# A change to a kernel

A Trainium2 kernel in raw Bass. Each change is traced through the code before it is run; then its result is given, and at the end why.

## The inputs

From the reference program:

~~~python
D_MODEL = 1024
BATCH = 1
SEQ = 512
DEPTH = 2
HEAD_DIM = 64
MOBA_HEADS = 8
SB_HEADS = 8
MOBA_WIDTH = MOBA_HEADS * HEAD_DIM
SB_WIDTH = SB_HEADS * HEAD_DIM
ATTN_IN = 3 * (MOBA_WIDTH + SB_WIDTH)
ATTN_OUT = MOBA_WIDTH + SB_WIDTH
MOBA_BLOCK = 256
MOBA_TOPK = 3
MOBA_Q_CHUNK = 32
SB_Q_BLOCK = 128
ROPE_THETA = 500000.0
ROPE_DIMS = HEAD_DIM // 4
GDN_HEADS = 8
GDN_HEAD_DIM = 128
GDN_WIDTH = GDN_HEADS * GDN_HEAD_DIM
GDN_IN = 4 * GDN_WIDTH + 2 * GDN_HEADS
GDN_CONV = 4
GDN_CHUNK = 64
FFN_HIDDEN = -(-8 * D_MODEL // (3 * 256)) * 256
N_EVEN = (DEPTH + 1) // 2
N_ODD = DEPTH // 2
EPS = 1e-6
GRID_W = 64
CTX_LEN = 256
N_GROUPS = 4
GROUP_W = D_MODEL // N_GROUPS
A_HEADS = GROUP_W // HEAD_DIM
A_KV_HEADS = A_HEADS // 2
A_WINDOW = 128
BLK = 128
CONV_CH = GROUP_W
CONV_K = 31
C_HEADS = GROUP_W // HEAD_DIM
C_QK_DIM = HEAD_DIM // 2
C_V_DIM = HEAD_DIM
D_HEADS = GROUP_W // HEAD_DIM
NA_KH = 8
NA_KW = 16
FFN_HIDDEN_2 = -(-8 * D_MODEL // (3 * 256)) * 256
def setup_inputs(seed=0):
    out = dict(first_inputs(seed))
    for name, value in second_inputs(seed + 1).items():
        if name != "x":
            out[name + "_2"] = value
    return out
def setup_inputs(seed=0):
    import zlib
    import numpy as np
    out = dict(_drawn_inputs(seed))
    spreads = {}
    factors = {'norm_mix_g': 2.925,
     'gdn_norm_g': 5.172,
     'attn_sink_2': 8.0,
     'conv_b_2': 8.0,
     'conv_ln_g_2': 3.568,
     'conv_ln_b_2': 21.39,
     'diff_lq1_2': 8.0,
     'diff_lk1_2': 8.0,
     'diff_lq2_2': 8.0,
     'diff_lk2_2': 8.0,
     'diff_subln_g_2': 4.237,
     'na_rpb_2': 44.154,
     'norm_ffn_g': 3.169}
    for name, (base, spread) in spreads.items():
        noise = np.random.default_rng([zlib.crc32(name.encode()), seed]).standard_normal(out[name].shape)
        drawn = base * np.exp(spread * noise) if base else spread * noise
        out[name] = jnp.asarray(drawn.astype(out[name].dtype))
    for name, factor in factors.items():
        out[name] = (out[name] * factor).astype(out[name].dtype)
    return out
~~~

## The kernel

This version passes the check below. Parts that the changes do not touch are left out, as marked.

~~~python
from contextlib import ExitStack
import numpy as np
# ... lines 3 to 8 stand in the diff
AX_X = mybir.AxisListType.X
P = 128
D = 1024
DC = D // P
T = 512
TC = 256
TA = T + TC
NT = T // P
F = 2816
FC = F // P
EPS = 1e-6
NEG = -1e30
# ... lines 21 to 27 stand in the diff
PI_A, PI_B = 6.28125, 0.0019350051879882812
PI_C = TWO_PI - PI_A - PI_B
ROUND = 12582912.0
CONST = {}
_at = 0
for _name, _w in [("ident", P), ("ones", P), ("tri", P), ("negtri", P), ("negones", P), ("perm_a1", P),
# ... lines 34 to 40 left out
for _name, _w in [("c1", DC), ("c2", 2 * DC), ("ada_b", 4 * 48), ("mix_g", 4 * DC), ("ffn_g", 4 * DC),
                  ("fin_g", 2 * DC), ("gconv", 4 * GC), ("gnorm", 1), ("alog", GH), ("dtb", GH),
                  ("sink", 2 * 4), ("cw", 2 * 2 * 31), ("cb", 2 * 2), ("lng", 2 * 2), ("lnb", 2 * 2),
                  ("lq", 2 * 4 * 32), ("subg", 2), ("rpb", 2 * 4 * 15)]:
# ... lines 45 to 76 stand in the diff
            return ctx.enter_context(nc.sbuf_tensor(name, shape, dt))
        def sem(name):
# ... lines 79 to 93 stand in the diff
            return CN[:, a:a + w]
        def par(name):
            a, w = PARAM[name]
            return PR[:, a:a + w]
        ident, ones = const("ident"), const("ones")
        loaded = sem("loaded")
        tile_loaded = [sem(f"tile_loaded{s}") for s in range(SLOTS)]
        tile_done = sem("tile_done")
        evac_done = sem("evac_done")
# ... lines 103 to 109 left out
        def sig(name):
            if name not in scratch:
                scratch[name] = sem(name)
            return scratch[name]
        class Chain:
            def __init__(self, eng, s):
                self.eng, self.s, self.n = eng, s, 0
            def __call__(self, ins):
                ins.then_inc(self.s, 1)
                self.n = self.n + 1
                self.eng.wait_ge(self.s, self.n)
        def over_tiles(eng, n, body, chain=None, g0=0):
            rounds = n // SLOTS
            if rounds > 1:
                base = chain.n if chain else 0
                per = 0
                with eng.Fori(0, rounds) as i:
                    if chain:
                        per = body.steps * SLOTS
                        chain.n = i * per + base
                    for u in range(SLOTS):
                        body(i * SLOTS + u, u, i)
                if chain:
                    chain.n = base + per * rounds
            else:
                for i in range(rounds):
                    for u in range(SLOTS):
                        body(i * SLOTS + u, u, i)
            for u in range(n - rounds * SLOTS):
                body(rounds * SLOTS + u, u, rounds)
        def over_pairs(eng, n, first, second, chain=None, steps=0):
            base = chain.n if chain else 0
            with eng.Fori(0, n // 2) as i:
                if chain:
                    chain.n = i * (2 * steps) + base
                for v in range(2):
                    first(i * 2 + v, v, i)
                    second(i * 2 + v, v, i)
            if chain:
                chain.n = base + steps * n
        class Phase:
            def __init__(self):
                self.n = 0
            def end(self, eng):
                self.n += 1
                eng.drain().then_inc(phase_done, 1)
                eng.wait_ge(phase_done, 4 * self.n)
        BASE = {}
        def base(who, name, count):
            key = (who, name)
            at = BASE.get(key, 0)
            BASE[key] = at + count
            return at
        SEG1 = [(0, T)]
        SEG2 = [(0, T), (T, TC)]
        def wait_tile(pe, name, u, i):
            g = G0[name] + u
            pe.wait_ge(tile_loaded[g % SLOTS], (i + g // SLOTS + 1) * 16)
            return g % SLOTS
        def pe_feature_tiles(pe, name, src, segs, n, first=0, chunks=2, nb=None):
            e0 = E0[name] + first
            nb = nb or 4 // len(segs)
            W = 4096 // nb
            def body(t, u, i):
                slot = wait_tile(pe, name, u + first, i)
                pe.wait_ge(evac_done, t + (e0 - nb + 1))
                buf = (u + first) % nb
                for j in range(chunks):
                    for s, (c0, w) in enumerate(segs):
                        o = buf * W + j * W // 2 + s * 512
                        for k in range(DC):
                            mm = pe.matmul(PS[:, o:o + w], ring[:, slot, k * 256 + j * P:k * 256 + (j + 1) * P],
                                           src[:, k, c0:c0 + w], start=k == 0, stop=k == DC - 1)
                mm.then_inc(tile_done, 1)
            over_tiles(pe, n, body)
        def act_copy_tiles(act, name, dst, segs, n, first=0, chunks=2, nb=None):
            g0 = G0[name] + first
            nb = nb or 4 // len(segs)
            W = 4096 // nb
            width = sum(w for _, w in segs)
            def body(t, u, i):
                act.wait_ge(tile_done, t + (g0 + 1))
                buf = (u + first) % nb
                act.activation(dst[:, bass.ds((t + first) * 2, chunks), 0:width],
                               PS[:, buf * W:buf * W + W].rearrange("p (j c) -> p j c", j=2)[:, 0:chunks, 0:width],
                               ACT.Copy).then_inc(evac_done, 1)
            over_tiles(act, n, body)
        def pe_token_tiles(pe, name, tokens, n, first, cols=256, nb=4):
            e0 = E0[name] + first
            W = 4096 // nb
            for t in range(n):
                slot = wait_tile(pe, name, first + t, 0)
                pe.wait_ge(evac_done, e0 + t - nb + 1)
# ... lines 203 to 207 left out
                mm.then_inc(tile_done, 1)
        def act_token_tiles(act, name, dst, tokens, n, first, cols=256, nb=4, col0=0):
            g0 = G0[name] + first
            W = 4096 // nb
            A = tokens // P
            for t in range(n):
                act.wait_ge(tile_done, g0 + t + 1)
                o = (first + t) % nb * W
                act.activation(dst[:, :, col0 + t * 256:col0 + t * 256 + cols],
                               PS[:, o:o + A * 256].rearrange("p (a c) -> p a c", a=A)[:, :, 0:cols],
                               ACT.Copy).then_inc(evac_done, 1)
        def dve_residual_tiles(dve, name, gate, segs, n):
            g0 = G0[name]
            nb = 4 // len(segs)
            W = 4096 // nb
            def body(t, u, i):
                dve.wait_ge(tile_done, t + (g0 + 1))
                buf = u % nb
                for j in range(2):
                    for s, (c0, w) in enumerate(segs):
                        o = buf * W + j * W // 2 + s * 512
                        m = t * 2 + j
                        ins = dve.scalar_tensor_tensor(
                            out=X[:, bass.ds(m, 1), c0:c0 + w], in0=PS[:, o:o + w].rearrange("p (a c) -> p a c", a=1),
                            scalar=gate[:, bass.ds(m, 1), s], in1=X[:, bass.ds(m, 1), c0:c0 + w],
# ... lines 233 to 324 stand in the diff
        def ada_steps(layer):
            return len(vectors(layer)) * DC - 1
        def dve_ada_tile(dve, layer, name, u, i, buf, chain, apart=4):
            g = G0[name] + u
            dve.wait_ge(tile_loaded[g % SLOTS], (i + g // SLOTS + 1) * 16)
            if g >= apart or not isinstance(i, int):
                dve.wait_ge(tile_done, i * SLOTS + (g - apart + 1))
# ... lines 332 to 345 left out
        def pe_ada_tile(pe, layer, n, buf):
            pe.wait_ge(sig("ada_weighted"), n + (ada_base(layer) + 1))
            for j in range(2):
                for v in range(len(vectors(layer))):
                    mm = pe.matmul(ADA_PS[:, bass.ds(n * 2 + j, 1), v], ACC[:, buf, v, j * P:(j + 1) * P], ones[:, 0:1],
                                   start=True, stop=True)
            mm.then_inc(tile_done, 1)
        def pe_ada0(pe):
            over_tiles(pe, ADA // 2, lambda t, u, i: pe_ada_tile(pe, 0, t, u % 2))
        def dve_ada0(dve, chain):
            def tile(u, i):
                dve_ada_tile(dve, 0, "ada0", u, i, u % 2, chain, apart=2)
            for u in range(SLOTS):
                tile(u, 0)
            base, per = chain.n, SLOTS * ada_steps(0)
# ... lines 361 to 366 left out
        def pe_attn_in(pe):
            e0 = E0["attn_in"]
            def features(m, v, i):
                slot = wait_tile(pe, "attn_in", 2 * v, i)
                pe.wait_ge(evac_done, m + (e0 - 1))
# ... lines 372 to 376 left out
                mm.then_inc(tile_done, 1)
            over_pairs(pe, 8, features, lambda m, v, i: pe_ada_tile(pe, 0, m + ADA // 2, v))
            for m in range(8, 12):
                slot = wait_tile(pe, "attn_in", 2 * m, 0)
                pe.wait_ge(evac_done, e0 + m - 1)
# ... lines 382 to 386 left out
                mm.then_inc(tile_done, 1)
                pe_ada_tile(pe, 0, m + ADA // 2, m % 2)
        def act_attn_in(act):
            g0 = G0["attn_in"]
            def features(m, v, i):
                act.wait_ge(tile_done, i * 4 + (g0 + 2 * v + 1))
                act.activation(QK1[:, bass.ds(m * 2, 2), :],
                               PS[:, v * 1024:(v + 1) * 1024].rearrange("p (j c) -> p j c", j=2),
                               ACT.Copy).then_inc(evac_done, 1)
            over_pairs(act, 8, features, lambda m, v, i: None)
            for m in range(8, 12):
                act.wait_ge(tile_done, g0 + 2 * m + 1)
                act.activation(V1[:, :, (m - 8) * 256:(m - 7) * 256],
                               PS[:, (m % 2) * 1024:(m % 2 + 1) * 1024].rearrange("p (a c) -> p a c", a=NT),
                               ACT.Copy).then_inc(evac_done, 1)
        def dve_attn_in(dve, chain):
            over_pairs(dve, 12, lambda m, v, i: dve_ada_tile(dve, 0, "attn_in", 2 * v + 1, i, v, chain),
                       lambda m, v, i: None, chain, ada_steps(0))
            dve_ada_end(dve, 0, "attn_in", chain)
        def dve_ada_end(dve, layer, name, chain, tiles=ADA):
            mod = MOD[:, layer % 2, :, :]
            n = 2 * tiles
            dve.wait_ge(tile_done, G0[name] + COUNT[name])
            bias = par("ada_b").rearrange("p (l n) -> p l n", l=4)[:, layer, :]
            for v in range(len(vectors(layer))):
                chain(dve.tensor_tensor(mod[:, 0:n, v], ADA_PS[:, 0:n, v], bias[:, 0:n], ALU.add))
                for which, row in ((0, DC), (1, 4 * DC)):
                    if row < n:
                        g = par("mix_g" if which == 0 else "ffn_g").rearrange("p (l k) -> p l k", l=4)[:, layer, :]
                        dve.scalar_tensor_tensor(out=GAIN[:, which, :, v], in0=mod[:, row:row + DC, v], scalar=1.0,
                                                 in1=g, op0=ALU.add, op1=ALU.mult)
        SQ = [WORK[:, 0:TA], WORK[:, TA:2 * TA]]
        RSTD = WORK[:, 2 * TA:3 * TA]
        def act_norm(act, segs, chain, shift=None):
            width = sum(w for _, w in segs)
            b_mm = base("act", "norm_summed", DC)
            b_h = base("act", "norm_scaled", DC)
            for k in range(DC):
                if k >= 2:
                    act.wait_ge(sig("norm_summed"), b_mm + k - 1)
                act.activation(SQ[k % 2][:, 0:width], X[:, k, 0:width], ACT.Square).then_inc(sig("norm_squared"), 1)
            act.wait_ge(sig("norm_summed"), b_mm + DC)
            chain(act.activation(RSTD[:, 0:width], PS[:, 0:width], ACT.Ln, scale=1.0 / D, bias=SM[:, 0:1]))
            act.activation(RSTD[:, 0:width], RSTD[:, 0:width], ACT.Exp, scale=-0.5).then_inc(sig("norm_rstd"), 1)
            for k in range(DC):
                act.wait_ge(sig("norm_scaled"), b_h + k + 1)
                if shift is not None:
                    for s, (c0, w) in enumerate(segs):
                        act.activation(H[:, k, c0:c0 + w], H[:, k, c0:c0 + w], ACT.Identity, bias=shift[:, k, s:s + 1])
        def pe_norm(pe, segs):
            b = base("pe", "norm_squared", DC)
            for k in range(DC):
                pe.wait_ge(sig("norm_squared"), b + k + 1)
                for c0, w in segs:
                    mm = pe.matmul(PS[:, c0:c0 + w], ones, SQ[k % 2][:, c0:c0 + w], start=k == 0, stop=k == DC - 1)
                mm.then_inc(sig("norm_summed"), 1)
        def dve_norm(dve, segs, gain):
            b = base("dve", "norm_rstd", 1)
            dve.wait_ge(sig("norm_rstd"), b + 1)
            for k in range(DC):
                for s, (c0, w) in enumerate(segs):
                    ins = dve.scalar_tensor_tensor(out=H[:, k, c0:c0 + w], in0=X[:, k, c0:c0 + w],
                                                   scalar=gain[:, k, s:s + 1], in1=RSTD[:, c0:c0 + w],
                                                   op0=ALU.mult, op1=ALU.mult)
                ins.then_inc(sig("norm_scaled"), 1)
# ... lines 452 to 459 left out
        def pe_attention(pe, jobs):
# ... lines 461 to 494 left out
            per = len(jobs[0]["q"])
# ... lines 496 to 504 left out
        def dve_attention(dve, jobs, chain):
# ... lines 506 to 510 left out
            def score_part(s):
                n, m = maps[s]
                job = jobs[n]
                per = len(job["q"])
# ... lines 515 to 517 left out
                if s >= bufs:
                    dve.wait_ge(sig("turned"), b_t + (s - bufs) // per + 1)
# ... lines 520 to 523 left out
                        ins = dve.tensor_scalar(S[:, o:o + w], src, job["scale"], None, ALU.mult)
                    else:
                        ins = dve.scalar_tensor_tensor(out=S[:, o:o + w], in0=src, scalar=job["scale"], in1=mask,
                                                       op0=ALU.mult, op1=ALU.add)
# ... lines 528 to 539 left out
            def weight_part(s):
# ... lines 541 to 549 left out
                if m == 1:
                    chain(dve.tensor_scalar(inv, inv, job["neg_lam"], None, ALU.mult))
                    dve.scalar_tensor_tensor(out=S[:, 0:nk], in0=S[:, 0:nk], scalar=inv,
                                             in1=S_SB[(s - 1) % bufs][:, 0:nk], op0=ALU.mult,
                                             op1=ALU.add).then_inc(sig("weights_ready"), 1)
# ... lines 555 to 751 left out
        CONV_IN = [WORK[:, n * 1030:n * 1030 + 1030].rearrange("p (j t) -> p j t", j=2) for n in range(2)]
# ... lines 753 to 768 left out
            def body(t, u, i):
                act.wait_ge(tile_done, t + (g0 + 1))
                act.wait_ge(sig("convolved"), t + (b + 7))
                act.activation(CONV_IN[u % 2][:, :, 3:3 + T], PS[:, (u % 4) * 1024:(u % 4 + 1) * 1024]
                               .rearrange("p (j c) -> p j c", j=2), ACT.Copy).then_inc(evac_done, 1)
                act.wait_ge(sig("convolved"), t + (b + 9))
                act.activation(GQ[:, bass.ds(t * 2, 2), :], CONV_OUT[u % 2].rearrange("p (j c) -> p j c", j=2),
                               ACT.Silu).then_inc(sig("conv_silu"), 1)
# ... lines 777 to 812 left out
            pe_feature_tiles(pe, "gdn_in", H, SEG1, 12)
            pe_feature_tiles(pe, "gdn_in", H, SEG1, 4, first=12)
            slot = wait_tile(pe, "gdn_in", 16, 0)
# ... lines 816 to 1209 left out
        def act_conv_norm(act, layer, chain):
# ... lines 1211 to 1220 left out
            act.activation(YR[:, 0:w], YR[:, 0:w], ACT.Exp, scale=-0.5).then_inc(sig("y_rstd"), 1)
            act.wait_ge(sig("y_normed"), bn + 1)
            act.activation(H[:, 2:4, 0:w], H[:, 2:4, 0:w], ACT.Silu)
        def dve_conv_norm(dve, layer, chain):
# ... lines 1225 to 1236 left out
            dve.wait_ge(sig("y_rstd"), b2 + 1)
# ... lines 1238 to 1252 left out
            dve.tensor_reduce(SM[:, 40:42], LTMP, AX_X, ALU.add).then_inc(sig("lam_sums"), 1)
# ... lines 1254 to 1260 left out
        def act_lambda(act):
            b = base("act", "lam_sums", 1)
            act.wait_ge(sig("lam_sums"), b + 1)
            act.activation(SM[:, 40:42], SM[:, 40:42], ACT.Exp).then_inc(sig("lam_exps"), 1)
        SLOTN = 14
        BT = WORK[:, 6 * TA:6 * TA + 4 * SLOTN * 64].rearrange("p (h s c) -> p h s c", h=4, s=SLOTN)
# ... lines 1267 to 1277 left out
        def dve_bias(dve, l):
            b = base("dve", "bias_ready", 8)
            for rnd in range(8):
                dve.wait_ge(sig("bias_ready"), b + rnd + 1)
                src = PS[:, rnd * 512:rnd * 512 + 448].rearrange("p (c h s) -> p h s c", c=8, h=4)
# ... lines 1283 to 1286 left out
        def mixer_jobs(layer):
# ... lines 1288 to 1291 left out
            for h in range(4):
# ... lines 1293 to 1296 left out
                for i in qtiles:
                    q = Q2[r, QA + h % 2, i * P:(i + 1) * P]
                    if i < NT:
                        lo, hi = max(i - 1, 0), min(i + 1, NT - 1)
# ... lines 1301 to 1314 left out
            for h in range(4):
                r = slice((h % 2) * 64, (h % 2) * 64 + 64)
                vs = lambda a: V2[:, a, 256 + h * 64:256 + h * 64 + 64]
                for i in qtiles:
                    q = Q2[r, QD + h // 2, i * P:(i + 1) * P]
                    kv = lambda a, b: Q2[r, KD + h // 2, a:b]
                    if i < NT:
                        ks = [(0, kv(0, T)), (512, kv(T, TA))]
                        bias = BT[:, h, 6 - 2 * i:14 - 2 * i, :].rearrange("p s c -> p (s c)")
# ... lines 1324 to 1344 left out
        def act_sub_norm(act, layer, chain):
            w = T if layer == LAST else TA
            b = base("act", "heads_summed", 2)
            for n in range(2):
                act.activation(WORK[:, n * TA:n * TA + w], H[:, 4 + n, 0:w], ACT.Square).then_inc(sig("heads_squared"), 1)
            for n in range(2):
# ... lines 1351 to 1353 left out
                act.activation(R, R, ACT.Exp, scale=-0.5).then_inc(sig("heads_rstd"), 1)
# ... lines 1355 to 1362 left out
        def dve_sub_norm(dve, layer, chain):
# ... lines 1364 to 1367 left out
            for n in range(2):
                dve.wait_ge(sig("heads_rstd"), b + n + 1)
                dve.scalar_tensor_tensor(out=H[:, 4 + n, 0:w], in0=H[:, 4 + n, 0:w], scalar=SM[:, 43:44],
                                         in1=WORK[:, (2 + n) * TA:(2 + n) * TA + w], op0=ALU.mult, op1=ALU.mult)
        block = ctx.enter_context(nc.Block())
        @block.sync
        def _(sp):
            sp.dma_start(PR[:, :], params).then_inc(loaded, 16)
            sp.dma_start(CN[:, :], consts).then_inc(loaded, 16)
# ... lines 1377 to 1389 stand in the diff
                    for u in range(SLOTS):
                        load(u, u, 0)
                    rounds = n // SLOTS
                    with sp.Fori(1, rounds) as i:
                        for u in range(SLOTS):
                            load(i * SLOTS + u, u, i)
                else:
                    over_tiles(sp, n, load)
            sp.wait_ge(sig("out_normed"), 1)
            sp.dma_start(outT, H[:, :, 0:T]).then_inc(stored, 16)
            sp.wait_ge(stored, 16)
        @block.tensor
        def _(pe):
# ... lines 1403 to 1405 left out
            for layer in range(4):
# ... lines 1407 to 1421 left out
                    pe_feature_tiles(pe, "attn_out", H, SEG1, 4)
# ... lines 1423 to 1434 left out
                    pe_feature_tiles(pe, "gdn_out", H, SEG1, 4)
                else:
# ... lines 1437 to 1445 left out
                    pe_attention(pe, doubles)
                    ph.end(pe)
                    pe_sub_norm(pe, layer)
# ... lines 1449 to 1460 stand in the diff
        @block.scalar
        def _(act):
# ... lines 1463 to 1465 left out
            act.activation(SC[:, :], PR[:, 0:3 * DC], ACT.Exp, scale=-1.0).then_inc(sig("c_exp"), 1)
            act.drain().then_inc(evac_done, 8)
            ph.end(act)
            for layer in range(4):
# ... lines 1470 to 1472 left out
                mod = MOD[:, layer % 2, :, :]
                act_norm(act, SEG2 if layer >= 2 else SEG1, chain, mod[:, 0:DC, :])
                ph.end(act)
                if layer == 0:
# ... lines 1477 to 1482 left out
                    act.activation(SIN1, SIN1, ACT.Copy, scale=const("sign")).then_inc(sig("angles_done"), 1)
# ... lines 1484 to 1500 left out
                else:
# ... lines 1502 to 1511 left out
                    act_attention(act, doubles, chain)
                    ph.end(act)
# ... lines 1514 to 1524 stand in the diff
        @block.vector
        def _(dve):
            ph = Phase()
            chain = Chain(dve, dve_chain)
            dve.memset(SM[:, 0:1], EPS)
            dve.memset(SM[:, 1:2], 1.0)
            dve.memset(SM[:, 2:3], P * EPS)
            dve.wait_ge(loaded, 64)
            dve.wait_ge(sig("c_exp"), 1)
            chain(dve.tensor_scalar(SC[:, :], SC[:, :], 1.0, None, ALU.add))
# ... lines 1535 to 1537 left out
            for layer in range(4):
                segs = SEG1 if layer < 2 or layer == LAST else SEG2
                if layer == 0:
                    dve_ada0(dve, chain)
                    ph.end(dve)
                mod = MOD[:, layer % 2, :, :]
                dve_norm(dve, SEG2 if layer >= 2 else SEG1, GAIN[:, 0, :, :])
                ph.end(dve)
                if layer == 0:
                    dve_angles(dve, chain)
                    dve_attn_in(dve, chain)
                    ph.end(dve)
                    dve.wait_ge(sig("angles_done"), 1)
# ... lines 1551 to 1556 left out
                    dve_residual_tiles(dve, "attn_out", mod[:, 2 * DC:3 * DC, :], SEG1, 4)
# ... lines 1558 to 1569 left out
                    dve_residual_tiles(dve, "gdn_out", mod[:, 2 * DC:3 * DC, :], SEG1, 4)
                else:
# ... lines 1572 to 1580 left out
                    dve_attention(dve, doubles, chain)
                    ph.end(dve)
                    dve_sub_norm(dve, layer, chain)
# ... lines 1584 to 1595 stand in the diff
                        chain(dve.tensor_copy(SM[:, 44:45], SM[:, 0:1]))
                        for k in range(DC):
                            ins = dve.tensor_copy(X[:, k, 0:T], H[:, k, 0:T])
# ... lines 1599 to 1602 left out
        def _(pool):
            ph = Phase()
            ph.end(pool)
            for layer in range(4):
# ... lines 1607 to 1613 left out
                elif layer == 1:
# ... lines 1615 to 1618 left out
                        ph.end(pool)
                        ph.end(pool)
                    ph.end(pool)
# ... lines 1622 to 1628 stand in the diff
def constants():
    c = np.zeros((P, CONST_W), np.float32)
    def put(name, v):
        a, w = CONST[name]
        c[:v.shape[0], a:a + w] = v
    i, j = np.arange(P)[:, None], np.arange(P)[None, :]
    put("ident", np.eye(P))
    put("ones", np.ones((P, P)))
# ... lines 1637 to 1671 left out
def axial_tables():
    out = np.zeros((P, 4, T), np.float32)
    t = np.arange(T)
    row, col = (t // 64).astype(np.float32), (t % 64).astype(np.float32)
# ... lines 1676 to 1685 left out
def column_tiles(w):
    n = w.shape[1] // 256
    return w.reshape(DC, P, n, 256).transpose(2, 1, 0, 3).reshape(n, P, TILE)
def padded(w, width=256):
    return np.pad(w, ((0, 0), (0, width - w.shape[1])))
def up_tiles(gate, up):
# ... lines 1692 to 1698 stand in the diff
def weight_tiles(i):
    w, d = [], []
    ada = [column_tiles(i["ada_w"][0]), column_tiles(i["ada_w"][1]), column_tiles(i["w_ada_2"][0]), column_tiles(i["w_ada_2"][1])]
    for layer in range(4):
        if layer < 2:
            if layer == 0:
                w.append(ada[0][:ADA // 2])
# ... lines 1706 to 1716 left out
        else:
# ... lines 1718 to 1723 left out
            up = up_tiles(i["w_gate_2"][l], i["w_up_2"][l])
# ... lines 1725 to 1727 left out
def parameters(i):
# ... lines 1729 to 1732 left out
    def cols(v):
# ... lines 1734 to 1755 left out
def kernel(**inputs):
# ... lines 1757 to 1767 left out
    args = [nc.dram_tensor(name, a.shape, mybir.dt.from_np(a.dtype), kind="ExternalInput").ap() for name, a in arrays.items()]
    args.append(nc.dram_tensor("outT", (P, DC, T), F32, kind="ExternalOutput").ap())
# ... lines 1770 to 1773 left out
~~~

## The check

Each version is built for the chip and then run in the instruction-level simulator with its race detector on. The run must end, and the outputs must be finite and agree with the reference within bounds. A version can fail by a data race, a semaphore race, a deadlock, NaN or inf, wrong values, a read of memory that it has not written, or a refusal by the build. The simulator fills memory that was never written with NaN and refuses most reads of bytes that still belong to an earlier tile.

## Change 1, to the kernel above

~~~diff
--- before.py
+++ after.py
@@ -3,6 +3,7 @@
 import concourse.bass as bass
 from concourse import mybir
 F32 = mybir.dt.float32
+F32R = mybir.dt.float32r
 I32 = mybir.dt.int32
 ALU = mybir.AluOpType
 ACT = mybir.ActivationFunctionType
@@ -21,7 +22,8 @@
 ADA = 24
 SLOTS = 4
 TILE = DC * 256
-DOWN = FC // 2 * P
+UP = FC // 2
+DOWN = UP * P
 GH = 8
 GC = 24
 TWO_PI = 2 * np.pi
@@ -45,32 +47,38 @@
     PARAM[_name] = (_at, _w)
     _at += _w
 PARAM_W = _at
+def passes(layer):
+    return [(0, 0, T), (1, T, TC)] if layer == 2 else [(0, 0, T)]
 def linear_plan():
     plan = []
     for layer in range(4):
         if layer == 0:
-            plan += [("ada0", "w", ADA // 2), ("attn_in", "w", ADA), ("attn_out", "w", 4)]
+            plan += [("ada0", "w", ADA // 2, 0, 1, None), ("attn_in", "w", ADA, 12, 1, None), ("attn_out", "w", 4, 4, 1, None)]
         elif layer == 1:
-            plan += [("gdn_in", "w", 17), ("gdn_out", "w", 4)]
+            plan += [("gdn_in", "w", 17, 17, 1, None), ("gdn_out", "w", 4, 4, 1, None)]
         else:
-            plan += [(f"in{layer}", "w", 11), (f"out{layer}", "w", 4)]
-        plan += [(f"up{layer}", "w", FC + (ADA if layer < 3 else 0)), (f"down{layer}", "d", 2 * DC)]
+            plan += [(f"in{layer}", "w", 11, 11, 1, None), (f"out{layer}", "w", 4, 4, 1, None)]
+        for s, _, _ in passes(layer):
+            for half in range(2):
+                up, down = f"up{layer}{s}{half}", f"down{layer}{s}{half}"
+                if s == 0:
+                    plan.append((up, "w", UP + (0 if layer == 3 else UP if half == 0 else ADA - UP), UP, 1, None))
+                    plan.append((down, "d", DC, DC, 1, None))
+                else:
+                    plan.append((up, "w", UP, UP, 2, f"up{layer}0{half}"))
+                    plan.append((down, "d", DC, DC, 1, f"down{layer}0{half}"))
     return plan
-def results(name, kind, n):
-    if name == "ada0":
-        return 0
-    return n // 2 if kind == "d" or name == "attn_in" else FC if name.startswith("up") else n
 def build_program(nc, w_tiles, d_tiles, xT, ctxT, positions, consts, params, rope_tables, outT):
-    COUNT = {name: n for name, _, n in linear_plan()}
+    COUNT = {step[0]: step[2] for step in linear_plan()}
     G0, E0, at, read = {}, {}, 0, 8
     FROM = {}
     seen = {"w": 0, "d": 0}
-    for name, kind, n in linear_plan():
-        G0[name], FROM[name] = at, seen[kind]
+    for name, kind, n, filled, _, again in linear_plan():
+        G0[name], FROM[name] = at, FROM[again] if again else seen[kind]
         E0[name] = read
         at += n
-        read += results(name, kind, n)
-        seen[kind] += n
+        read += filled
+        seen[kind] += 0 if again else n
     ctx = ExitStack()
     with ctx:
         def sb(name, shape, dt=F32):
@@ -79,15 +87,32 @@
             return ctx.enter_context(nc.semaphore(name))
         ring = sb("ring", [P, SLOTS, TILE])
         X = sb("X", [P, DC, TA])
-        H = sb("H", [P, DC, TA])
-        BIG = sb("BIG", [P, FC * TA])
-        WORK = sb("WORK", [P, 9216])
         CN = sb("CN", [P, CONST_W])
         PR = sb("PR", [P, PARAM_W])
         MOD = sb("MOD", [P, 2, 48, 2])
         GAIN = sb("GAIN", [P, 2, DC, 2])
         SC = sb("SC", [P, 3 * DC])
         SM = sb("SM", [P, 64])
+        ACC = sb("ACC", [P, 2, 2, 256])
+        with ExitStack() as mixer:
+            def part(name, shape, dt=F32):
+                return mixer.enter_context(nc.sbuf_tensor(name, shape, dt))
+            H = part("H", [P, DC, TA])
+            BIG = part("BIG", [P, FC * TA])
+            WORK = part("WORK", [P, 9216])
+        with ExitStack() as ffn:
+            def part(name, shape, dt=F32R):
+                return ffn.enter_context(nc.sbuf_tensor(name, shape, dt))
+            H_HI, H_LO = part("H_HI", [P, DC, T]), part("H_LO", [P, DC, T])
+            W_HI, W_LO = part("W_HI", [P, 2, TILE]), part("W_LO", [P, 2, TILE])
+            GATED = part("GATED", [P, 2, T], F32)
+            HIDDEN = part("HIDDEN", [P, 2, T], F32)
+            with ExitStack() as hidden:
+                HID_HI = hidden.enter_context(nc.sbuf_tensor("HID_HI", [P, UP, T], F32R))
+                HID_LO = hidden.enter_context(nc.sbuf_tensor("HID_LO", [P, UP, T], F32R))
+            NORMED = part("NORMED", [P, DC, T], F32)
+            FFN_SQ = part("FFN_SQ", [P, 2, T], F32)
+            FFN_RSTD = part("FFN_RSTD", [P, T], F32)
         PS = ctx.enter_context(nc.psum_tensor("PS", [P, 4096], F32))
         def const(name):
             a, w = CONST[name]
@@ -233,92 +258,176 @@
                             op0=ALU.mult, op1=ALU.add)
                 ins.then_inc(evac_done, 1)
             over_tiles(dve, n, body)
-        HID = BIG[:, :].rearrange("p (k t) -> p k t", k=FC)
-        def pe_down(pe, name, segs):
+        SPLIT, _n = {}, 0
+        for _step in linear_plan():
+            if _step[0].startswith(("up", "down")):
+                SPLIT[_step[0]] = _n
+                _n += _step[3]
+        FFN_ORDER = list(SPLIT)
+        def side(name):
+            return COUNT[name] > UP
+        def parts_of(name):
+            return TILE if name.startswith("up") else DOWN
+        def round_tile(act, name, u, i, m, first=False):
+            g = G0[name] + u
+            apart = 2 if side(name) else 1
+            b = (SPLIT[name] + (u // apart if not isinstance(m, int) else m)) % 2
+            act.wait_ge(tile_loaded[g % SLOTS], (i + g // SLOTS + 1) * 16)
+            if not first:
+                act.wait_ge(tile_done, i * SLOTS + (g - 2 * apart + 1))
+            w = parts_of(name)
+            act.activation(W_HI[:, b, 0:w], ring[:, g % SLOTS, 0:w], ACT.Copy).then_inc(sig("tile_rounded"), 1)
+        def rest_tile(dve, name, u, i, m):
+            g = G0[name] + u
+            apart = 2 if side(name) else 1
+            b = (SPLIT[name] + (u // apart if not isinstance(m, int) else m)) % 2
+            dve.wait_ge(sig("tile_rounded"), m + (SPLIT[name] + 1))
+            w = parts_of(name)
+            dve.tensor_tensor(W_LO[:, b, 0:w], ring[:, g % SLOTS, 0:w], W_HI[:, b, 0:w].bitcast(F32),
+                              ALU.subtract).then_inc(sig("tile_split"), 1)
+        def over_own(eng, name, body, between=None, chain=None, steps=0):
+            pairs = side(name)
+            n = UP if name.startswith("up") else DC
+            per = 2 if pairs else SLOTS
+            apart = SLOTS // per
+            rounds = (n - 1) // per
+            base = chain.n if chain else 0
+            def step(m, v, i):
+                if pairs and between:
+                    between(m, v * apart + 1, i)
+                body(m, v * apart, i)
+            with eng.Fori(0, rounds) as i:
+                if chain:
+                    chain.n = i * (per * steps) + base
+                for v in range(per):
+                    step(i * per + v, v, i)
+            if chain:
+                chain.n = base + per * steps * rounds
+            for m in range(rounds * per, n):
+                step(m, m, 0)
+        def next_own(eng, name, split, m, u, i):
+            n = UP if name.startswith("up") else DC
+            if not isinstance(m, int) or m < n - 1:
+                split(eng, name, u + (2 if side(name) else 1), i, m + 1)
+            elif FFN_ORDER.index(name) % 4 < 3:
+                split(eng, FFN_ORDER[FFN_ORDER.index(name) + 1], 0, 0, 0)
+        def pe_three(pe, o, w, hi, lo, x_hi, x_lo, n):
+            for k in range(n):
+                pe.matmul(PS[:, o:o + w], hi(k), x_hi(k), start=k == 0, stop=False)
+                pe.matmul(PS[:, o:o + w], hi(k), x_lo(k), start=False, stop=False)
+                mm = pe.matmul(PS[:, o:o + w], lo(k), x_hi(k), start=False, stop=k == n - 1)
+            return mm
+        def pe_up(pe, layer, name, w):
             e0 = E0[name]
-            def body(t, u, i):
-                slot = wait_tile(pe, name, u, i)
-                if u % 2 == 0:
-                    pe.wait_ge(evac_done, i * 2 + (e0 + u // 2 - 1))
-                buf = (u // 2) % 2
-                for s, (c0, w) in enumerate(segs):
-                    o = buf * 1024 + s * 512
-                    for k in range(FC // 2):
-                        kk = (u % 2) * (FC // 2) + k
-                        mm = pe.matmul(PS[:, o:o + w], ring[:, slot, k * P:(k + 1) * P], HID[:, kk, c0:c0 + w],
-                                       start=kk == 0, stop=kk == FC - 1, skip_group_check=True)
+            def product(m, u, i):
+                v = u // (2 if side(name) else 1)
+                b = (SPLIT[name] + v) % 2
+                pe.wait_ge(sig("tile_split"), m + (SPLIT[name] + 1))
+                pe.wait_ge(evac_done, m + (e0 - 1))
+                for j in range(2):
+                    col = lambda k: slice(k * 256 + j * P, k * 256 + (j + 1) * P)
+                    mm = pe_three(pe, (v % 2) * 1024 + j * 512, w, lambda k: W_HI[:, b, col(k)], lambda k: W_LO[:, b, col(k)],
+                                  lambda k: H_HI[:, k, 0:w], lambda k: H_LO[:, k, 0:w], DC)
                 mm.then_inc(tile_done, 1)
-            over_tiles(pe, 2 * DC, body)
-        def dve_down(dve, name, gate, segs):
+            if side(name):
+                half = int(name[-1])
+                with pe.Fori(0, UP // 2) as i:
+                    for v in range(2):
+                        product(i * 2 + v, 2 * v, i)
+                        pe_ada_tile(pe, layer + 1, i * 2 + (half * UP + v), v)
+                product(UP - 1, 2 * (UP - 1), 0)
+                for m in range(UP - 1, COUNT[name] - UP):
+                    pe_ada_tile(pe, layer + 1, half * UP + m, m % 2)
+            else:
+                over_own(pe, name, product)
+        def act_up(act, name, w):
+            g0, e0 = G0[name], E0[name]
+            apart = 2 if side(name) else 1
+            def body(m, u, i):
+                v = u // apart % 2
+                next_own(act, name, round_tile, m, u, i)
+                act.wait_ge(tile_done, i * SLOTS + (g0 + u + 1))
+                act.wait_ge(evac_done, m + (e0 - 1))
+                act.activation(GATED[:, v, 0:w], PS[:, v * 1024:v * 1024 + w], ACT.Silu).then_inc(sig("gate_silu"), 1)
+                act.wait_ge(evac_done, m + (e0 + 1))
+                act.activation(HID_HI[:, bass.ds(m, 1), 0:w], HIDDEN[:, v:v + 1, 0:w], ACT.Copy).then_inc(sig("hidden_rounded"), 1)
+            over_own(act, name, body)
+        def dve_up(dve, layer, name, w, chain):
+            apart = 2 if side(name) else 1
+            b = base("dve", "gate_silu", UP)
+            b2 = base("dve", "hidden_rounded", UP)
+            def body(m, u, i):
+                v = u // apart % 2
+                next_own(dve, name, rest_tile, m, u, i)
+                dve.wait_ge(sig("gate_silu"), m + (b + 1))
+                dve.tensor_tensor(HIDDEN[:, v, 0:w], GATED[:, v, 0:w], PS[:, v * 1024 + 512:v * 1024 + 512 + w],
+                                  ALU.mult).then_inc(evac_done, 1)
+                dve.wait_ge(sig("hidden_rounded"), m + (b2 + 1))
+                dve.tensor_tensor(HID_LO[:, bass.ds(m, 1), 0:w], HIDDEN[:, v:v + 1, 0:w],
+                                  HID_HI[:, bass.ds(m, 1), 0:w].bitcast(F32), ALU.subtract).then_inc(sig("hidden_split"), 1)
+            over_own(dve, name, body,
+                     lambda m, u, i: dve_ada_tile(dve, layer + 1, name, u, i, (u // 2) % 2, chain), chain,
+                     ada_steps(layer + 1) if side(name) else 0)
+            if side(name):
+                for m in range(UP, COUNT[name] - UP):
+                    dve_ada_tile(dve, layer + 1, name, UP + m, 0, m % 2, chain, apart=2)
+                if name[-1] == "1":
+                    dve_ada_end(dve, layer + 1, name, chain)
+        def pe_down(pe, name, w):
             e0 = E0[name]
+            def product(m, u, i):
+                b, o = (SPLIT[name] + u) % 2, 2048 + (u % 2) * 512
+                pe.wait_ge(sig("tile_split"), m + (SPLIT[name] + 1))
+                pe.wait_ge(evac_done, m + (e0 - 1))
+                col = lambda k: slice(k * P, (k + 1) * P)
+                pe_three(pe, o, w, lambda k: W_HI[:, b, col(k)], lambda k: W_LO[:, b, col(k)],
+                         lambda k: HID_HI[:, k, 0:w], lambda k: HID_LO[:, k, 0:w], UP).then_inc(tile_done, 1)
+            over_own(pe, name, product)
+        def act_down(act, name):
+            over_own(act, name, lambda m, u, i: next_own(act, name, round_tile, m, u, i))
+        def dve_down(dve, name, gate, c0, w):
             g0 = G0[name]
-            def body(t, u, i):
-                if u % 2 == 0:
-                    return
-                dve.wait_ge(tile_done, t + (g0 + 1))
-                buf = (u // 2) % 2
-                m = i * 2 + u // 2
-                for s, (c0, w) in enumerate(segs):
-                    o = buf * 1024 + s * 512
-                    ins = dve.scalar_tensor_tensor(
-                        out=X[:, bass.ds(m, 1), c0:c0 + w], in0=PS[:, o:o + w].rearrange("p (a c) -> p a c", a=1),
-                        scalar=gate[:, bass.ds(m, 1), s], in1=X[:, bass.ds(m, 1), c0:c0 + w],
-                        op0=ALU.mult, op1=ALU.add)
-                ins.then_inc(evac_done, 1)
-            over_tiles(dve, 2 * DC, body)
-        def up_columns(v, segs):
-            if len(segs) == 1:
-                return [v * 1024], [v * 1024 + 512]
-            return [v * 1536, v * 1536 + 1024], [v * 1536 + 512, v * 1536 + 1280]
-        def pe_up(pe, layer, segs):
-            name = f"up{layer}"
-            e0 = E0[name]
-            def product(slot, m, v):
-                pe.wait_ge(evac_done, m + (e0 - 1))
-                for j, cols in enumerate(up_columns(v, segs)):
-                    for o, (c0, w) in zip(cols, segs):
-                        for k in range(DC):
-                            mm = pe.matmul(PS[:, o:o + w], ring[:, slot, k * 256 + j * P:k * 256 + (j + 1) * P],
-                                           H[:, k, c0:c0 + w], start=k == 0, stop=k == DC - 1)
-                mm.then_inc(tile_done, 1)
-            if layer == 3:
-                over_tiles(pe, FC, lambda t, u, i: product(wait_tile(pe, name, u, i), t, u % 2))
-                return
-            over_pairs(pe, FC, lambda m, v, i: product(wait_tile(pe, name, 2 * v, i), m, v),
-                       lambda m, v, i: pe_ada_tile(pe, layer + 1, m, v))
-            for n in range(FC, ADA):
-                pe_ada_tile(pe, layer + 1, n, n % 2)
-        def act_up(act, layer, segs):
-            g0, e0 = G0[f"up{layer}"], E0[f"up{layer}"]
-            def silu(m, v, done):
-                act.wait_ge(tile_done, done)
-                act.wait_ge(evac_done, m + (e0 - 1))
-                for o, (c0, w) in zip(up_columns(v, segs)[0], segs):
-                    ins = act.activation(WORK[:, v * TA + c0:v * TA + c0 + w], PS[:, o:o + w], ACT.Silu)
-                ins.then_inc(sig("gate_silu"), 1)
-            if layer == 3:
-                over_tiles(act, FC, lambda t, u, i: silu(t, u % 2, t + (g0 + 1)))
-            else:
-                over_pairs(act, FC, lambda m, v, i: silu(m, v, i * 4 + (g0 + 2 * v + 1)), lambda m, v, i: None)
-        def dve_up(dve, layer, segs, chain):
-            name = f"up{layer}"
-            b = base("dve", "gate_silu", FC)
-            def hidden(m, v):
-                dve.wait_ge(sig("gate_silu"), m + (b + 1))
-                for o, (c0, w) in zip(up_columns(v, segs)[1], segs):
-                    ins = dve.tensor_tensor(HID[:, bass.ds(m, 1), c0:c0 + w],
-                                            WORK[:, v * TA + c0:v * TA + c0 + w].rearrange("p (a c) -> p a c", a=1),
-                                            PS[:, o:o + w].rearrange("p (a c) -> p a c", a=1), ALU.mult)
-                ins.then_inc(evac_done, 1)
-            if layer == 3:
-                over_tiles(dve, FC, lambda t, u, i: hidden(t, u % 2))
-                return
-            over_pairs(dve, FC, lambda m, v, i: dve_ada_tile(dve, layer + 1, name, 2 * v + 1, i, v, chain),
-                       lambda m, v, i: hidden(m, v), chain, ada_steps(layer + 1))
-            for n in range(FC, ADA):
-                dve_ada_tile(dve, layer + 1, name, FC + n, 0, n % 2, chain, apart=2)
-            dve_ada_end(dve, layer + 1, name, chain)
-        ACC = WORK[:, 3072:4096].rearrange("p (b v c) -> p b v c", b=2, v=2)
+            def body(m, u, i):
+                next_own(dve, name, rest_tile, m, u, i)
+                dve.wait_ge(tile_done, i * SLOTS + (g0 + u + 1))
+                o = 2048 + (u % 2) * 512
+                dve.scalar_tensor_tensor(out=X[:, bass.ds(m, 1), c0:c0 + w], in0=PS[:, o:o + w].rearrange("p (a c) -> p a c", a=1),
+                                         scalar=gate[:, bass.ds(m, 1)], in1=X[:, bass.ds(m, 1), c0:c0 + w],
+                                         op0=ALU.mult, op1=ALU.add).then_inc(evac_done, 1)
+            over_own(dve, name, body)
+        def act_ffn_norm(act, name, c0, w, chain, shift):
+            round_tile(act, name, 0, 0, 0, first=True)
+            b_mm = base("act", "ffn_summed", DC)
+            b_n = base("act", "ffn_scaled", DC)
+            for k in range(DC):
+                if k >= 2:
+                    act.wait_ge(sig("ffn_summed"), b_mm + k - 1)
+                act.activation(FFN_SQ[:, k % 2, 0:w], X[:, k, c0:c0 + w], ACT.Square).then_inc(sig("ffn_squared"), 1)
+            act.wait_ge(sig("ffn_summed"), b_mm + DC)
+            chain(act.activation(FFN_RSTD[:, 0:w], PS[:, 0:w], ACT.Ln, scale=1.0 / D, bias=SM[:, 0:1]))
+            act.activation(FFN_RSTD[:, 0:w], FFN_RSTD[:, 0:w], ACT.Exp, scale=-0.5).then_inc(sig("ffn_rstd"), 1)
+            for k in range(DC):
+                act.wait_ge(sig("ffn_scaled"), b_n + k + 1)
+                act.activation(H_HI[:, k, 0:w], NORMED[:, k, 0:w], ACT.Identity, bias=shift[:, k:k + 1]).then_inc(sig("ffn_rounded"), 1)
+        def pe_ffn_norm(pe, w):
+            b = base("pe", "ffn_squared", DC)
+            for k in range(DC):
+                pe.wait_ge(sig("ffn_squared"), b + k + 1)
+                pe.matmul(PS[:, 0:w], ones, FFN_SQ[:, k % 2, 0:w], start=k == 0, stop=k == DC - 1).then_inc(sig("ffn_summed"), 1)
+        def dve_ffn_norm(dve, name, c0, w, gain, shift):
+            rest_tile(dve, name, 0, 0, 0)
+            b = base("dve", "ffn_rstd", 1)
+            b_r = base("dve", "ffn_rounded", DC)
+            b_n = base("dve", "ffn_scaled", DC)
+            dve.wait_ge(sig("ffn_rstd"), b + 1)
+            for k in range(DC):
+                dve.scalar_tensor_tensor(out=NORMED[:, k, 0:w], in0=X[:, k, c0:c0 + w], scalar=gain[:, k:k + 1],
+                                         in1=FFN_RSTD[:, 0:w], op0=ALU.mult, op1=ALU.mult).then_inc(sig("ffn_scaled"), 1)
+            dve.wait_ge(sig("ffn_scaled"), b_n + DC)
+            for k in range(DC):
+                dve.wait_ge(sig("ffn_rounded"), b_r + k + 1)
+                dve.scalar_tensor_tensor(out=H_LO[:, k, 0:w], in0=NORMED[:, k, 0:w], scalar=shift[:, k:k + 1],
+                                         in1=H_HI[:, k, 0:w].bitcast(F32), op0=ALU.add, op1=ALU.subtract)
         ADA_PS = PS[:, 3072:3072 + 96].rearrange("p (n v) -> p n v", v=2)
         def vectors(layer):
             return [SC[:, 0:DC]] if layer < 2 else [SC[:, DC + v:3 * DC:2] for v in range(2)]
@@ -1377,13 +1486,13 @@
             sp.dma_start(X[:, :, 0:T], xT).then_inc(loaded, 16)
             sp.dma_start(X[:, :, T:TA], ctxT).then_inc(loaded, 16)
             sp.dma_start(POS.bitcast(I32), positions.to_broadcast([P, T])).then_inc(tables_loaded, 16)
-            for name, kind, n in linear_plan():
+            for name, kind, n, _, step, _ in linear_plan():
                 src, width = (w_tiles, TILE) if kind == "w" else (d_tiles, DOWN)
-                def load(t, u, i, name=name, src=src, width=width):
+                def load(t, u, i, name=name, src=src, width=width, step=step):
                     g = G0[name] + u
                     if G0[name] + u >= SLOTS or not isinstance(i, int) or i > 0:
                         sp.wait_ge(tile_done, t + (G0[name] - SLOTS + 1))
-                    at = t + FROM[name]
+                    at = t * step + FROM[name]
                     sp.dma_start(ring[:, g % SLOTS:g % SLOTS + 1, 0:width],
                                  src[bass.ds(at, 1), :, :].rearrange("a p c -> p a c")).then_inc(tile_loaded[g % SLOTS], 16)
                 if G0[name] == 0:
@@ -1449,12 +1558,14 @@
                     ph.end(pe)
                     pe_feature_tiles(pe, f"out{layer}", H, segs, 4)
                 ph.end(pe)
-                pe_norm(pe, segs)
-                ph.end(pe)
-                pe_up(pe, layer, segs)
-                ph.end(pe)
-                pe_down(pe, f"down{layer}", segs)
-                ph.end(pe)
+                for s, c0, w in passes(layer):
+                    pe_ffn_norm(pe, w)
+                    ph.end(pe)
+                    for half in range(2):
+                        pe_up(pe, layer, f"up{layer}{s}{half}", w)
+                        ph.end(pe)
+                        pe_down(pe, f"down{layer}{s}{half}", w)
+                        ph.end(pe)
                 if layer in (1, 3):
                     pe_norm(pe, SEG1)
                     ph.end(pe)
@@ -1514,11 +1625,14 @@
                     act_sub_norm(act, layer, chain)
                     ph.end(act)
                 ph.end(act)
-                act_norm(act, segs, chain, mod[:, 3 * DC:4 * DC, :])
-                ph.end(act)
-                act_up(act, layer, segs)
-                ph.end(act)
-                ph.end(act)
+                for s, c0, w in passes(layer):
+                    act_ffn_norm(act, f"up{layer}{s}0", c0, w, chain, mod[:, 3 * DC:4 * DC, s])
+                    ph.end(act)
+                    for half in range(2):
+                        act_up(act, f"up{layer}{s}{half}", w)
+                        ph.end(act)
+                        act_down(act, f"down{layer}{s}{half}")
+                        ph.end(act)
                 if layer in (1, 3):
                     act_norm(act, SEG1, chain)
                     ph.end(act)
@@ -1584,12 +1698,14 @@
                     ph.end(dve)
                     dve_residual_tiles(dve, f"out{layer}", mod[:, 2 * DC:3 * DC, :], segs, 4)
                 ph.end(dve)
-                dve_norm(dve, segs, GAIN[:, 1, :, :])
-                ph.end(dve)
-                dve_up(dve, layer, segs, chain)
-                ph.end(dve)
-                dve_down(dve, f"down{layer}", mod[:, 5 * DC:6 * DC, :], segs)
-                ph.end(dve)
+                for s, c0, w in passes(layer):
+                    dve_ffn_norm(dve, f"up{layer}{s}0", c0, w, GAIN[:, 1, :, s], mod[:, 3 * DC:4 * DC, s])
+                    ph.end(dve)
+                    for half in range(2):
+                        dve_up(dve, layer, f"up{layer}{s}{half}", w, chain)
+                        ph.end(dve)
+                        dve_down(dve, f"down{layer}{s}{half}", mod[:, 5 * DC:6 * DC, s], c0, w)
+                        ph.end(dve)
                 if layer in (1, 3):
                     dve_norm(dve, SEG1, FIN_G[layer // 2])
                     if layer == 1:
@@ -1622,7 +1738,7 @@
                 else:
                     for _ in range(5):
                         ph.end(pool)
-                for _ in range(4):
+                for _ in range(1 + 5 * len(passes(layer))):
                     ph.end(pool)
                 if layer in (1, 3):
                     ph.end(pool)
@@ -1692,7 +1808,7 @@
     g, u = gate.reshape(D, FC, P), up.reshape(D, FC, P)
     return column_tiles(np.stack([g, u], 2).reshape(D, 2 * F))
 def down_tiles(w):
-    return w.reshape(2, FC // 2, P, DC, P).transpose(3, 0, 2, 1, 4).reshape(2 * DC, P, DOWN)
+    return w.reshape(2, FC // 2, P, DC, P).transpose(0, 3, 2, 1, 4).reshape(2 * DC, P, DOWN)
 def in_turn(a, b):
     n = len(a)
     return np.concatenate([np.stack([a, b[:n]], 1).reshape(2 * n, P, TILE), b[n:]])
~~~

### Trace

1. Diff in order.
 - `F32R` and `UP` = 11 are added; `DOWN` = 1408 keeps its value.
 - `linear_plan` splits up/down into halves, with fields for filled results, source step and re-read. `G0`, `E0` and `FROM` follow.
 - SBUF: `ACC` becomes its own buffer. `H/BIG/WORK` share space with `H_HI/H_LO/W_HI/W_LO/GATED/HIDDEN`, then `HID_*` over `NORMED/FFN_SQ/FFN_RSTD`.
 - New helpers `round_tile` (ACT), `rest_tile` (DVE), `over_own`, `next_own` use semaphores `tile_rounded`, `tile_split`.
 - Up uses PSUM columns 0 to 2047 (banks 0-3), down banks 4-5, ada bank 6.
 - A new norm uses the `ffn_*` semaphores and bank 0.
 - The SP load gains `step`; phase counts and `down_tiles` order change.

2. Host order. Up tiles were own0, ada0, ..., own21, ada21, ada22, ada23 if `in_turn` is used in the hidden lines. Half 0 takes 22 tiles, ending at ada10. Half 1 takes 24: own11 at offset 22, ending with ada23. The second pass of layer 2 uses `t * step + FROM`, so own tile t sits at 2t. `transpose(0, 3, 2, 1, 4)` puts all 8 tiles of a half together, as `DC` per down step needs. The indices agree.

3. Phases. Each pass ends 1 norm + 2·(up, down) = 5 phases on PE, ACT and DVE. Pool does `1 + 5 * len(passes(layer))`; the 1 matches the lone `ph.end` before the loop. Balanced.

4. Space. `ffn` takes 32 KiB (`H_*`) + 32 KiB (`W_*`) + 8 KiB + 44 KiB (`HID_*`) = 116 KiB. `mixer` takes 24 + 66 + 36 = 126 KiB, so the overlay fits beneath it. Growth is the 4 KiB of `ACC`. The width of `CN` is left out, so the full total cannot be formed.

5. Does the overlay race? The first `W_HI` write is in `act_ffn_norm`, after a phase end following the out projection. `NORMED` lies over `HID_HI`, but norm and up are separated by `ph.end`, whose drains join PE, ACT, DVE and Pool. Within the norm, `FFN_SQ[k%2]` waits `b_mm + k - 1`, `FFN_RSTD` goes through `chain`, and DVE waits `ffn_scaled` for its own `NORMED` and `ffn_rounded` for `H_HI`. Ordered.

6. Operands: the lower parts are made with `W_HI.bitcast(F32)`, which is SBUF fp32 data. The matmuls take F32R on both sides and write fp32 PSUM. `GATED` is in SBUF and only one DVE input is PSUM. Nothing illegal shows.

7. Up half 0, layer 0. `over_own`: per = 2, rounds = 5, m = 0..9, then tail m = 10.
 - Trip i=0, v=0: ACT rounds tile u=2 into the other W buffer, waiting `tile_done` ≥ G0 + 2 - 3.
 - For tile m+1 at g, the wait g - 3 says tile g-4 is finished, which is own m-1, the last user of that W buffer. Good in the middle as well (i=2).
 - PE product m waits `evac_done` ≥ e0 + m - 1, so m-2 is evacuated from its PSUM pair.
 - `HIDDEN[v]`: the DVE write at m+2 waits `gate_silu` m+2, issued by ACT after it waited on `evac_done` and read `HIDDEN` for m. ACT completion of that copy is also covered by `hidden_rounded`, which DVE waited on at m.

8. Up00 tail, m=10: `next_own` goes to `down00` tile 0, apart 1. Its g is G0[up00]+22, and the wait is `tile_done` ≥ g - 1 = G0[up00]+21. That covers own10 (u=20). The buffer's previous user is own9 (u=18). Safe. Own10 needs `tile_split` 10, produced in body 9, so there is no cycle here.

9. Down00: n = 8, per = 4, rounds = (8-1)//4 = 1, so m = 0..3 come from Fori and m = 4..7 from the tail. Within down, tile m+1 waits `tile_done` ≥ g - 1, so tile g-2, the user of its buffer, is done. Does the crossing into `up01` keep this?
 - ACT, m=6, rounds down tile 7. With G = G0[up01], g = G-1, and the wait is `tile_done` ≥ G-2: down tiles 0..5 are finished.
 - ACT, m=7: `FFN_ORDER.index(name) % 4` is 1, so it calls `round_tile(act, "up01", 0, 0, 0)`. Here `side("up01")` is 24 > 11, so `apart` = 2 and the wait is `tile_done` ≥ G - 4 + 1 = G-3: only down tiles 0..4.
 - The buffer is `b` = SPLIT[up01] % 2, and SPLIT[up01] = SPLIT[down00] + 8. Down tile 6 uses (SPLIT[down00]+6) % 2, the same buffer. Tile 6 sits at G-2, and its completion needs `tile_done` ≥ G-1.
 The stride of 2 is right inside a side phase but not for its first tile, whose predecessors are adjacent down tiles.

10. Can another wait order it? `tile_loaded` for tile G follows the SP wait t + G - SLOTS + 1 = G-3, again weaker. The `act_down` body has no other wait and the phase end comes afterwards. PE meanwhile runs 33 matmuls per down tile reading `W_HI[:, b, ...]` and `W_LO[:, b, ...]`. Once tile 5 is done, ACT needs about 1408 elements for tile 7, then begins 2048 elements over tile 6's buffer; by the ScalarE rate of the Trainium skill that is about a microsecond later. PE needs at least about 7 µs for 33 matmuls of 512 columns. The overlap is real. This is an unordered write against PE reads, in layer 0.

11. Up01 tail, further on. Own10 body calls `round_tile` for `down01`, waiting `tile_done` ≥ G0[up01] + 23. By then PE can reach product 10 (21) and ada 10 (22). Ada 11 waits for `ada_weighted` of n = 22, which DVE makes only after `over_own` ends. DVE body 10 waits `tile_rounded` of that very ACT copy. ACT waits PE, PE waits DVE, DVE waits ACT: a cycle. The increment lies in left-out lines 332 to 345, but the call order is printed. It would hang, after the place in step 9.

12. Remaining: the ada tails use `apart=2` and buffers m%2 on both sides, u=22 and 23, consistent. `evac_done` counts of 11 and 8 match `filled`.

13. Weighing: both faults look schedule-independent. The W buffer race comes at the end of down00 in layer 0; the hang comes one phase later, at the end of up01. The race detector should stop the run first with an unordered ACT write to `W_HI` against PE's reads for down tile 6. The forecast is a data race, with a deadlock as the next most likely report.

Verdict before the run: it fails with a data race (chance of passing: 2 in 100).

### Result

The version failed with a data race.

~~~text
RaceCondition: Single-core race (core 0)
WRITE(W_HI) without proper synchronization with prior op READ(W_HI) which is PE instruction #1478, but this WRITE is only synchronized with PE instructions through #1476.
Prior Instruction I-2849 :  PE Matmult out=[dt.float32@PS_set+2048:[[4096, 128], [1, 512]]] in=[dt.float32r@HID_LO_set:[[5632, 128], [1, 512]], dt.float32r@W_HI_set+2048:[[4096, 128], [1, 128]]] start_tensor_calc=False stop_tensor_calc=False tile_size=(128, 128) tile_position=(0, 0) 
Current Instruction I-13810 : ACT Activation wait:S[tile_done]>=67 out=[dt.float32r@W_HI_set+2048:[[4096, 128], [1, 2048]]] in=[dt.float32@ring_set+4096:[[8192, 128], [1, 2048]], 0, 1, 0] func=ActivationFunctionType.Copy  update:S[tile_rounded]++1
~~~

## Trying a fix

Step 9: `G0["up01"]` is 70, so its `tile_done` wait is 67, while down tile 6 still reads `W_HI` buffer 1 and needs 69. Step 11's cycle shares the slip. Separately, `dve_ada_end` overwrites `GAIN` before layer 2's second pass; both are mended.

~~~diff
--- before.py
+++ after.py
@@ -275,5 +275,9 @@
             act.wait_ge(tile_loaded[g % SLOTS], (i + g // SLOTS + 1) * 16)
             if not first:
-                act.wait_ge(tile_done, i * SLOTS + (g - 2 * apart + 1))
+                done = i * SLOTS + (g - 2 * apart + 1)
+                if isinstance(m, int) and m == 0:
+                    prev = FFN_ORDER[FFN_ORDER.index(name) - 1]
+                    done = G0[prev] + (2 * UP - 3 if side(prev) else COUNT[prev] - 1)
+                act.wait_ge(tile_done, done)
             w = parts_of(name)
             act.activation(W_HI[:, b, 0:w], ring[:, g % SLOTS, 0:w], ACT.Copy).then_inc(sig("tile_rounded"), 1)
@@ -372,6 +376,6 @@
                 for m in range(UP, COUNT[name] - UP):
                     dve_ada_tile(dve, layer + 1, name, UP + m, 0, m % 2, chain, apart=2)
-                if name[-1] == "1":
-                    dve_ada_end(dve, layer + 1, name, chain)
+            if layer < 3 and name == f"up{layer}{passes(layer)[-1][0]}1":
+                dve_ada_end(dve, layer + 1, f"up{layer}01", chain)
         def pe_down(pe, name, w):
             e0 = E0[name]
~~~

The first tile that `next_own` rounds across a phase end now waits for the last but one own tile before it: `G0` + 7 after a down half, + 19 after a side up half, + 10 otherwise. At `up01` the load of `down01` needs only 21, reachable before ada 11. `GAIN` is now replaced after the last feed-forward norm of layer 2, and bank 6 keeps its sums until then. What remains is mixer data in left-out lines that the overlay may spoil. Chance of passing: 76 in 100.

The patched version passed the check.

The pass confirms that the patched version has neither the race nor the hang. It was not run on a chip. Both hunks ran together, so the run does not single out the `GAIN` hunk or show that layer 2 gave wrong values before. Inside a phase the waits stay the same and only the first tile after a crossing gets a recounted one, so the patch cures the fault. The prefetch across phases and all of change 1 stay. The cycle of step 11 rests on the left-out `ada_weighted` increment.

## Why change 1 failed

The rule comes from the code: where no phase end lies between them, the wait for a W buffer must count that buffer's last reader, and the stride of 2 holds only inside a side phase. Before the change PE read the ring directly, and the SP wait, which counts every tile by one `SLOTS` stride, guarded it in every phase. `rest_tile`, which waits on `tile_rounded`, is ordered behind the ACT wait as well.

The second rule, which no run tested alone: a buffer with a single copy for all layers may be filled for the next layer only after this layer's last read. `GAIN` has no copy per layer, and it was safe while one norm served both segments before `dve_up`.

The Trainium skill's overview calls unsynced concurrent access to one memory a real hazard between engines, so a chip could multiply tile 6 with overwritten weights. Not run.

The trace in hindsight. The forecast of a data race was right, and step 9 decided it. The names `up00`, `up01`, `down00` and `down01` in the trace and in the try leave out the pass digit: the plan's keys are `up000`, `up001`, `down000` and `down001`. Step 10's order is confirmed by the message; its 7 µs is an estimate that no run tested.

Step 11's hang recounts correctly: the wait of G0 + 23 needs ada 11, while DVE is held at `tile_rounded`. No run shows it, and it rests on the left-out `ada_weighted` increment. The patched version lacks it: its wait is G0 + 19, and the load asks for G0 + 21, which needs own tile 10 but not ada 10 or 11. Step 2 assumed the hidden use of `in_turn`.

Missed: in layer 2, `dve_ada_end` after `up201` overwrites `GAIN` before `dve_ffn_norm` reads it in the second pass. The patched version calls it after `up211`; no run shows the fault by itself.

To carry over. When a double buffer is carried across phases whose tiles advance a shared counter by different strides, recompute at each crossing which count its last reader raises, and check that this count can be reached before the waiting engine's partners need it. When one pass is split into two, check also that nothing prepared for the next layer replaces what the second pass still reads.
